# A change to a kernel

A Trainium2 kernel in raw Bass. Each change is traced through the code before it is run; then its result is given, and at the end why.

## The inputs

From the reference program:

~~~python
D_MODEL = 1024
BATCH = 1
SEQ = 256
DEPTH = 2
HEAD_DIM = 64
N_HEADS_DIFF = 4
N_HEADS_DIL = 6
N_HEADS_MOBA = 6
N_HEADS_MIX = N_HEADS_DIFF + N_HEADS_DIL + N_HEADS_MOBA
MIX_WIDTH = N_HEADS_MIX * HEAD_DIM
DIFF_HALF = HEAD_DIM // 2
ROPE_THETA = 500000.0
ROPE_FRACTION = 4
DILATED_PAIRS = ((128, 1), (512, 4), (2048, 16))
MOBA_BLOCK = 256
MOBA_TOPK = 3
MOBA_Q_CHUNK = 64
Q_BLOCK = 128
MEM_LEN = 256
N_HEADS_MEM = 4
MEM_WIDTH = N_HEADS_MEM * HEAD_DIM
D_FF = -(-(8 * D_MODEL) // (3 * 256)) * 256
EPS = 1e-6
kernel_name = "hymba_style_diff_dilated_moba_hybrid"
_drawn_inputs = setup_inputs
def setup_inputs(seed: int = 0) -> dict:
    key = jax.random.key(seed)
    ks = iter(jax.random.split(key, 40))
    def nrm(shape, scale):
        return jax.random.normal(next(ks), shape, dtype=jnp.float32) * scale
    def gain(shape):
        return 1.0 + nrm(shape, 0.02)
    L = DEPTH
    return {
        "x": nrm((BATCH, SEQ, D_MODEL), 1.0),
        "mem": nrm((BATCH, MEM_LEN, D_MODEL), 1.0),
        "positions": jnp.broadcast_to(jnp.arange(SEQ, dtype=jnp.int32)[None, :], (BATCH, SEQ)),
        "norm_mix": gain((L, D_MODEL)),
        "w_in": nrm((L, D_MODEL, 3 * MIX_WIDTH), D_MODEL ** -0.5),
        "qn_diff": gain((L, DIFF_HALF)),
        "kn_diff": gain((L, DIFF_HALF)),
        "lambda_q1": nrm((L, DIFF_HALF), 0.1),
        "lambda_k1": nrm((L, DIFF_HALF), 0.1),
        "lambda_q2": nrm((L, DIFF_HALF), 0.1),
        "lambda_k2": nrm((L, DIFF_HALF), 0.1),
        "subln_diff": gain((L, HEAD_DIM)),
        "qn_dil": gain((L, HEAD_DIM)),
        "kn_dil": gain((L, HEAD_DIM)),
        "qn_moba": gain((L, HEAD_DIM)),
        "kn_moba": gain((L, HEAD_DIM)),
        "w_out": nrm((L, MIX_WIDTH, D_MODEL), MIX_WIDTH ** -0.5),
        "norm_cross": gain((L, D_MODEL)),
        "norm_mem": gain((L, D_MODEL)),
        "w_mq": nrm((L, D_MODEL, MEM_WIDTH), D_MODEL ** -0.5),
        "w_mkv": nrm((L, D_MODEL, 2 * MEM_WIDTH), D_MODEL ** -0.5),
        "qn_mem": gain((L, HEAD_DIM)),
        "kn_mem": gain((L, HEAD_DIM)),
        "w_mo": nrm((L, MEM_WIDTH, D_MODEL), MEM_WIDTH ** -0.5),
        "norm_ffn": gain((L, D_MODEL)),
        "w_gate_up": nrm((L, D_MODEL, 2 * D_FF), D_MODEL ** -0.5),
        "w_down": nrm((L, D_FF, D_MODEL), D_FF ** -0.5),
    }
def setup_inputs(seed=0):
    import zlib
    import numpy as np
    out = dict(_drawn_inputs(seed))
    spreads = {}
    factors = {'norm_mix': 2.747,
     'qn_diff': 6.413,
     'kn_diff': 6.077,
     'lambda_q1': 8.0,
     'subln_diff': 4.376,
     'qn_dil': 8.0,
     'kn_dil': 8.0,
     'qn_moba': 8.0,
     'kn_moba': 8.0,
     'norm_cross': 8.0,
     'norm_mem': 8.0,
     'qn_mem': 8.0,
     'kn_mem': 8.0,
     'norm_ffn': 2.97}
    for name, (base, spread) in spreads.items():
        noise = np.random.default_rng([zlib.crc32(name.encode()), seed]).standard_normal(out[name].shape)
        drawn = base * np.exp(spread * noise) if base else spread * noise
        out[name] = __import__('jax').numpy.asarray(drawn.astype(out[name].dtype))
    for name, factor in factors.items():
        out[name] = (out[name] * factor).astype(out[name].dtype)
    return out
~~~

## The kernel

This version passes the check below. Parts that the changes do not touch are left out, as marked.

~~~python
import math
from contextlib import ExitStack
import numpy as np
import concourse.bass as bass
from concourse import mybir
P = 128
F32 = mybir.dt.float32
F32R = mybir.dt.float32r
I32 = mybir.dt.int32
ALU = mybir.AluOpType
ACT = mybir.ActivationFunctionType
AX_X = mybir.AxisListType.X
D = 1024
SEQ = 256
DEPTH = 2
HD = 64
HEADS = 16
DIFF, DIL, MOBA = 4, 6, 6
MEM_HEADS = 4
MEM_W = MEM_HEADS * HD
# ... lines 21 to 23 left out
T = SEQ // P
# ... lines 25 to 38 left out
SOFTMAXES = [(h, (h % 2) * HD + a * 32, 32) for h in range(DIFF) for a in range(2)]
SOFTMAXES += [(h, (h % 2) * HD, HD) for h in range(DIFF, HEADS)]
NS = len(SOFTMAXES)
# ... lines 42 to 49 left out
        self.sem, self.per_layer = sem, per_layer
    def at(self, layer, k):
        return layer * self.per_layer + k
def trunk(nc, x, mem, w, gains, consts, out):
    with ExitStack() as ctx:
        def sb(name, shape, dt=F32):
            return ctx.enter_context(nc.sbuf_tensor(name, shape, dt))
        def signal(name, per_layer=1):
            return Signal(ctx.enter_context(nc.semaphore(name)), per_layer)
# ... lines 59 to 63 left out
        both = sb("both", [P, 2, KC, SEQ], F32R)
        thi, tlo = both[:, 0], both[:, 1]
        mhi, mlo = (sb(n, [P, KC, SEQ], F32R) for n in ("mhi", "mlo"))
        qkv = sb("qkv", [P, T, 3 * D])
        qT_at = nc.sbuf_base
        qT = sb("qT", [P, KC, SEQ])
        kT = sb("kT", [P, KC, SEQ])
        hhi = nc.alloc_sbuf_tensor_at("hhi", [P, KC, SEQ], F32R, offset=qT_at)
        hlo = nc.alloc_sbuf_tensor_at("hlo", [P, KC, SEQ], F32R, offset=qT_at + 4 * KC * SEQ)
        sq = sb("sq", [P, T * D])
        prob = [sq[:, 512 * b:512 * b + 512] for b in range(4)]
# ... lines 75 to 77 left out
        kvm = sb("kvm", [P, T, 2 * MEM_W])
        kmT = sb("kmT", [P, 2, SEQ])
        qm = sb("qm", [P, T, MEM_W])
        qmT = sb("qmT", [P, 2, SEQ])
        om = sb("om", [P, T, MEM_W])
        ahi = [sb(f"ahi{b}", [P, SEQ], F32R) for b in range(2)]
        alo = [sb(f"alo{b}", [P, SEQ], F32R) for b in range(2)]
# ... lines 85 to 89 left out
        rs_diag = qkv[:, 1, 0:SEQ]
        rs_row = qkv[:, 1, SEQ:2 * SEQ]
        m_probT = [qkv[:, 0, 512 * i:512 * i + 512] for i in range(4)]
# ... lines 93 to 132 left out
        nm = sb("nm", [P, NS, T])
        zs = sb("zs", [P, NS, T])
        rz = sb("rz", [P, HEADS, T])
        lam_z = sb("lam_z", [P, 2, T])
        var_x = sb("var_x", [P, T])
        qscale = sb("qscale", [P, T, MEM_HEADS])
        ps = ctx.enter_context(nc.psum_tensor("ps", [P, 8, 512], F32))
        def banks(a, b):
            return ps[:, a:b, :].rearrange("p b n -> p (b n)")
        def quarter(a, q):
            t, h = divmod(q, 2)
# ... lines 144 to 202 left out
        pT_out = signal("pT_out", HEADS)
        pv = signal("pv", HEADS)
        o_read = signal("o_read", 1)
        kmT_ps, kmT_out = signal("kmT_ps", 1), signal("kmT_out", 1)
        qmT_ps, qmT_out = signal("qmT_ps", T), signal("qmT_out", T)
# ... lines 208 to 214 stand in the diff
        gu_done = signal("gu_done", FCH + 1)
        gate_done = signal("gate_done", FCH)
        silu_done = signal("silu_done", FCH)
        glu = signal("glu", FCH)
        act_hi = signal("act_hi", FCH)
# ... lines 220 to 225 left out
        dve_chain = signal("dve_chain")
        pool_chain = signal("pool_chain")
        def rotary(part, rot, scratch):
# ... lines 229 to 233 left out
            cos, sin = (tab[:, part, i, :, at:at + 2 * half].unsqueeze(2).to_broadcast((P, T, groups, 2 * half))
# ... lines 235 to 242 left out
        def raw_level(layer, u, pair=0):
# ... lines 244 to 249 left out
        def fill(u, pair=0):
            return u // RING + pair
        def used_before(layer, u, pair=0):
            return used[u % RING].at(layer, fill(u, pair))
        def used_after(layer, u, pair=0):
            return used[u % RING].at(layer, fill(u, pair) + 1)
        def row_gains(layer, u):
            if not U_MKV <= u < U_OUT:
                return [(slice(0, 2048 if u // 2 != U_MQ // 2 else 4 * MEM_W), None)]
            return [(slice(512 * k, 512 * k + 512), g_rows[:, layer, G_MEM, 4 * (u - U_MKV) + k:4 * (u - U_MKV) + k + 1])
                    for k in range(4)]
        def chunk_of_x(layer, b, q, k):
            t, h = divmod(q, 2)
# ... lines 263 to 276 left out
        def _(sp):
            x_in = x.rearrange("b (t p) d -> p (b t) d", p=P)
            def x_quarter(q):
                t, h = divmod(q, 2)
# ... lines 281 to 339 left out
        def _(pool):
            links = [0]
            def link(ins):
                links[0] += 1
                ins.then_inc(pool_chain.sem, 1)
                pool.wait_ge(pool_chain.sem, links[0])
            def angles():
# ... lines 347 to 353 left out
                for i, quarter in ((0, 0.25), (1, 0.0)):
                    ins = pool.tensor_scalar(turns[:, i], ang[:, i], 1.0 / (2.0 * math.pi), quarter, ALU.mult, ALU.add)
                link(ins)
                link(pool.tensor_scalar(turns, turns, magic, None, ALU.add))
                link(pool.tensor_scalar(turns, turns, -magic, None, ALU.add))
# ... lines 359 to 363 left out
                for n in range(len(TWO_PI)):
                    link(pool.tensor_tensor(flat, flat, two_pi[n], ALU.add))
                link(pool.tensor_scalar(ang[:, 0], ang[:, 0], math.pi / 2, None, ALU.add))
# ... lines 367 to 378 left out
            def norm_heads(y, gain, ready):
                link(pool.tensor_tensor(h_root[:], h_var[:], minus_half[:], ALU.pow))
                r = h_root[:].rearrange("p (t h) -> p t h", t=T).unsqueeze(3).to_broadcast((P, T, 4, HD))
                link(pool.tensor_tensor(y, y, r, ALU.mult))
                pool.tensor_tensor(y, y, gain.unsqueeze(1).unsqueeze(1).to_broadcast((P, T, 4, HD)), ALU.mult)\
# ... lines 384 to 436 left out
        def _(act):
# ... lines 438 to 440 left out
            def split_hi(layer, u, pair=0):
# ... lines 442 to 458 left out
                for cols, gain in row_gains(layer, u):
                    if gain is None:
                        ins = act.activation(whi[s][:, cols], raw[s][:, cols], ACT.Copy)
                    else:
                        ins = act.activation(whi[s][:, cols], raw[s][:, cols], ACT.Copy, scale=gain)
                ins.then_inc(hi_done[s].sem, 1)
            def x_hi(layer, b, q):
# ... lines 466 to 468 left out
                for k in range(4):
                    c, tok, gain = chunk_of_x(layer, b, q, k)
                    ins = act.activation(thi[:, c, tok], ps[:, X_BANKS[b][q], k * P:(k + 1) * P], ACT.Copy, scale=gain)
                ins.then_inc(t_hi.sem, 1)
            def mem_hi(q):
                act.wait_ge(m_ps.sem, q + 1)
                act.activation(quarter(mhi, q), bank_as_chunks(MEM_BANKS[q]), ACT.Copy).then_inc(m_hi.sem, 1)
            def squares_of_x(layer, n, t):
# ... lines 477 to 481 left out
                ins = act.activation(sq[:, t * D:(t + 1) * D], xs[:, t, :], ACT.Square,
                                     accum_out=ss[:, t:t + 1])
                if n == 1 or t == T - 1:
                    ins.then_inc(ss_done.sem, 1)
            for layer in range(DEPTH):
                if layer == 0:
# ... lines 488 to 494 left out
                    act.dma_start(small[:].rearrange("p l n -> p (l n)"),
                                  gains["small"].to_broadcast((P, DEPTH * N_SMALL))).then_inc(s_small.sem, 16)
# ... lines 497 to 502 left out
                def chunk_out(i, t):
# ... lines 504 to 510 left out
                    act.activation(qkv[:, t, 512 * c:512 * c + 512], ps[:, proj_bank(i, t), :], ACT.Copy,
                                   scale=rs[:, 0, t:t + 1]).then_inc(proj_out.sem, 1)
# ... lines 513 to 518 left out
                def qkT_out(e):
# ... lines 520 to 522 left out
                    if e % 2:
                        ins = act.activation(dst[:, j:j + 2, :].rearrange("p k n -> p (k n)"), ps[:, bank, :], ACT.Copy)
                    elif e == 0:
                        ins = act.activation(dst[:, j:j + 2, :].rearrange("p k n -> p (k n)"), ps[:, bank, :], ACT.Copy,
                                             scale=k_col[:, layer, 0:1])
                    else:
                        for n in range(2):
                            ins = act.activation(dst[:, j + n, :], ps[:, bank, SEQ * n:SEQ * n + SEQ], ACT.Copy,
                                                 scale=k_col[:, layer, 1 + n:2 + n])
                    ins.then_inc(qkT_act.sem, 1)
                def exps(n):
                    act.wait_ge(nmax.sem, nmax.at(layer, n + 1))
                    for t, (a, b) in enumerate(((0, P), (P, 3 * P))):
                        ins = act.activation(prob[n % 4][:, a:b], prob[n % 4][:, a:b], ACT.Exp,
                                             bias=nm[:, n, t:t + 1], scale=-1.0,
                                             accum_out=zs[:, n, t:t + 1])
                    ins.then_inc(probs.sem, 1)
                def probT_out(m):
# ... lines 541 to 543 left out
                    act.activation(probT[m % 3], ps[:, 2, 0:384], ACT.Copy).then_inc(pT_out.sem, 1)
                def square_sub():
                    act.wait_ge(o_read.sem, o_read.at(layer, 1))
                    act.activation(om[:], heads[:, :, 0:DIFF * HD], ACT.Square).then_inc(sub_sq.sem, 1)
                def square_keys():
                    act.wait_ge(reduced.sem, reduced.at(layer, 4))
                    act.activation(sqc[:, :, 0:MEM_W], kvm[:, :, 0:MEM_W], ACT.Square).then_inc(km_sq.sem, 1)
                def heads_hi(e):
# ... lines 552 to 555 left out
                    act.activation(hhi[:, H_CHUNKS[e]:H_CHUNKS[e] + 2, :].rearrange("p k n -> p (k n)"), ps[:, H_BANKS[e], :],
                                   ACT.Copy).then_inc(h_hi.sem, 1)
                def mkv_tile(t):
# ... lines 559 to 564 left out
                    act.activation(kvm[:, t, :], ps[:, MKV_BANKS[t], :], ACT.Copy, scale=mem_r[:, t:t + 1])\
                       .then_inc(mkv_out.sem, 1)
                for g in range(6, LAST + 1):
# ... lines 568 to 605 left out
                    if layer == 0 and g == MEM_SQ_AT:
                        act.wait_ge(s_mem.sem, 16)
                        act.wait_ge(ss_done.sem, 1)
                        for t in range(T):
                            ins = act.activation(sq[:, t * D:(t + 1) * D], mem_sb[:, t, :], ACT.Square,
                                                 accum_out=mem_ss[:, t:t + 1])
                        ins.then_inc(s_memss.sem, 1)
                    if layer == 0 and g == LAM_AT + 3:
                        act.wait_ge(s_lam.sem, 1)
                        act.activation(lam_exp[:], lam_dot[:], ACT.Exp).then_inc(s_lam.sem, 1)
                heads_hi(3)
                act.wait_ge(kmT_ps.sem, kmT_ps.at(layer, 1))
                act.activation(kmT[:].rearrange("p j n -> p (j n)"), ps[:, 3, :], ACT.Copy)\
# ... lines 619 to 624 left out
                def query_out(t):
# ... lines 626 to 629 left out
                    act.activation(qm[:, t, :], ps[:, QM_BANKS[t], 0:MEM_W], ACT.Copy).then_inc(mq_out.sem, 1)
                def queryT_out(t):
                    act.wait_ge(qmT_ps.sem, qmT_ps.at(layer, t + 1))
                    act.activation(qmT[:, :, t * P:(t + 1) * P], ps[:, MEM_T_BANKS[t], 0:SEQ].rearrange("p (j n) -> p j n", j=2),
                                   ACT.Copy).then_inc(qmT_out.sem, 1)
                def mem_exps(i):
                    t, j = divmod(i, 2)
# ... lines 637 to 649 stand in the diff
                queryT_out(0)
                x_hi(layer, X_CROSS, 3)
                mem_exps(0)
                mem_exps(1)
                query_out(1)
                act.wait_ge(m_pT_ps.sem, m_pT_ps.at(layer, 1))
                act.activation(m_probT[0], ps[:, M_PT_BANKS[0], :], ACT.Copy).then_inc(m_pT_act.sem, 1)
                queryT_out(1)
                split_hi(layer, U_MO)
# ... lines 659 to 672 stand in the diff
                    squares_of_x(layer, 2, t)
                split_hi(layer, U_FFN + 2)
                def small_step(pair, b):
                    act.wait_ge(used[(U_FFN + b) % RING].sem, used_after(layer, U_FFN + b, pair))
                    if not_first(pair):
                        act.wait_ge(gu_done.sem, gu_done.at(layer, pair * 2 + b - 1))
                    act.activation(small_gu[b], gu_banks(b, 1), ACT.Copy).then_inc(small_out.sem, 1)
# ... lines 680 to 703 left out
                def small_half(j):
# ... lines 705 to 709 left out
                    act.activation(small_gu[1][:, j, :], ps[:, 2 + j, 256:512], ACT.Copy).then_inc(small_out.sem, 1)
# ... lines 711 to 716 left out
        def _(dve):
            links = [0]
            def link(ins):
                links[0] += 1
                ins.then_inc(dve_chain.sem, 1)
                dve.wait_ge(dve_chain.sem, links[0])
# ... lines 723 to 732 left out
            def rsqrt(n):
                v, h, y, t = (a[:, 0:n] for a in (nv, nh, ny, nt))
                dve.tensor_scalar(h, v, -0.5, None, ALU.mult)
                link(dve.tensor_scalar(y.bitcast(I32), v.bitcast(I32), -0.5, 1597463007.0, ALU.mult, ALU.add))
                for _ in range(3):
                    link(dve.tensor_tensor(t, y, h, ALU.mult))
                    link(dve.tensor_tensor(t, t, y, ALU.mult))
                    link(dve.scalar_tensor_tensor(y, t, 1.5, y, ALU.add, ALU.mult))
            def minus_rsqrt(n, out):
                v, h, y, t = (a[:, 0:n] for a in (nv, nh, ny, nt))
                dve.tensor_scalar(h, v, 0.5, None, ALU.mult)
                link(dve.tensor_scalar(y.bitcast(I32), v.bitcast(I32), -0.5, 1597463007.0, ALU.mult, ALU.add))
                for step in range(3):
                    link(dve.tensor_tensor(t, y, h, ALU.mult))
                    link(dve.tensor_tensor(t, t, y, ALU.mult))
                    if step < 2:
                        link(dve.scalar_tensor_tensor(y, t, -1.5, y, ALU.add, ALU.mult))
                    else:
                        link(dve.scalar_tensor_tensor(out, t.rearrange("p (t g) -> p t g", t=T), -1.5,
                                                      y.rearrange("p (t g) -> p t g", t=T), ALU.add, ALU.mult))
            def mean_eps(dst, sums, width):
                link(dve.tensor_scalar(dst, sums, 1.0 / width, EPS, ALU.mult, ALU.add))
# ... lines 755 to 760 left out
            def ask_roots_of_x(layer, norm):
                dve.wait_ge(ss_done.sem, ss_done.at(layer, (1, None, 4)[norm]))
                ask_root(dve.tensor_scalar(nv[:, 0:T], ss[:], 1.0 / D, EPS, ALU.mult, ALU.add))
# ... lines 764 to 766 left out
            def x_lo(layer, b, q):
                dve.wait_ge(t_hi.sem, t_hi.at(layer, 4 * b + place_of_x(layer, b, q) + 1))
                for k in range(4):
                    c, tok, gain = chunk_of_x(layer, b, q, k)
                    ins = dve.scalar_tensor_tensor(tlo[:, c, tok], ps[:, X_BANKS[b][q], k * P:(k + 1) * P], gain,
                                                   thi[:, c, tok].bitcast(F32), ALU.mult, ALU.subtract)
# ... lines 773 to 779 left out
            def per_head(r, heads):
                return r.unsqueeze(3).to_broadcast((P, T, heads, HD))
            def add_to_x(layer, stage, t, bank, scale=None, columns=(0, 1)):
                for c in columns:
# ... lines 784 to 789 left out
                    if scale is None:
                        ins = dve.tensor_tensor(xs[:, t, cols], ps[:, bank(t, c), :], xs[:, t, cols], ALU.add)
                    else:
                        ins = dve.scalar_tensor_tensor(xs[:, t, cols], ps[:, bank(t, c), :], scale[:, t:t + 1],
                                                       xs[:, t, cols], ALU.mult, ALU.add)
                    ins.then_inc(x_new.sem, 1)
            def lambdas():
                dve.wait_ge(s_small.sem, 16)
                for i in range(2):
                    for l in range(DEPTH):
                        link(dve.tensor_tensor_reduce(nt[:, 0:32], lam_in[2 * i][:, l, :], lam_in[2 * i + 1][:, l, :],
                                                      1.0, 0.0, ALU.mult, ALU.add, lam_dot[:, i, l:l + 1]))
# ... lines 802 to 806 left out
            def lambda_ends():
                dve.wait_ge(s_lam.sem, 2)
                link(dve.tensor_tensor(neg_lam[:], lam_exp[:, 1, :], lam_exp[:, 0, :], ALU.subtract))
                for l in range(DEPTH):
                    ins = dve.tensor_scalar(neg_lam[:, l:l + 1], neg_lam[:, l:l + 1], -lam_init(l), None, ALU.add)
# ... lines 812 to 815 left out
            for layer in range(DEPTH):
                if layer == 0:
# ... lines 818 to 822 left out
                    for k in range(4):
# ... lines 824 to 826 left out
                        elif k == 2:
# ... lines 828 to 843 left out
                def reduce_squares(e):
# ... lines 845 to 847 left out
                    dve.tensor_reduce(g32[:, part, :, 0:512 // w], sqc[:].rearrange("p t (g w) -> p t g w", w=w), AX_X,
                                      ALU.add).then_inc(reduced.sem, 1)
# ... lines 850 to 872 left out
                def norm_k(half):
# ... lines 874 to 877 left out
                    if half == 0:
                        dve.tensor_scalar(v[:, :, 0:8], sums[:, :, 0:8], 1.0 / 32, EPS, ALU.mult, ALU.add)
                        two = sums[:, :, 8:16].rearrange("p t (g w) -> p t g w", w=2)
                        link(dve.tensor_tensor(v[:, :, 8:12], two[:, :, :, 0], two[:, :, :, 1], ALU.add))
# ... lines 882 to 887 left out
                    if half == 0:
                        z = y[:, :, 0:256].rearrange("p t (g w) -> p t g w", w=32)
                        dve.tensor_tensor(z, z, r[:, :, 0:8].unsqueeze(3).to_broadcast((P, T, 8, 32)), ALU.mult)
# ... lines 891 to 894 left out
                    dve.tensor_tensor(z, z, r.unsqueeze(3).to_broadcast((P, T, w, HD)), ALU.mult).then_inc(scaled.sem, 1)
                def rope_k(half):
                    dve.wait_ge(s_tab.sem, s_tab.at(layer, 1))
                    dve.wait_ge(scaled.sem, scaled.at(layer, 2 * half + 1))
                    for i, rot in enumerate(ROT[half]):
# ... lines 900 to 903 left out
                        ins = dve.tensor_tensor(v[:, :, :, hi], m[0][:, :, :, hi], m[1][:, :, :, lo], ALU.add)
# ... lines 905 to 918 left out
                def mask_max(n):
# ... lines 920 to 927 left out
                    for t, (a, b) in enumerate(((0, P), (P, 3 * P))):
                        scale = -float(rows) ** -0.5 if kind else q_root[:, t, n:n + 1]
                        ins = dve.tensor_tensor_reduce(prob[n % 4][:, a:b], ps[:, n % 2, a:b], masks[:, kind, a:b],
                                                       scale, -3.0 * NEG, ALU.add, ALU.min,
                                                       nm[:, n, t:t + 1])
                    ins.then_inc(nmax.sem, 1)
                def combine(h):
                    n = 2 * h
                    dve.wait_ge(probs.sem, probs.at(layer, n + 2))
                    link(dve.reciprocal(lam_z[:, 0, :], zs[:, n + 1, :]))
                    link(dve.scalar_tensor_tensor(lam_z[:, 1, :], lam_z[:, 0, :], neg_lam[:, layer:layer + 1],
                                                  zs[:, n, :], ALU.mult, ALU.mult))
                    p1, p2 = prob[n % 4], prob[(n + 1) % 4]
                    for t, (a, b) in enumerate(((0, P), (P, 3 * P))):
                        ins = dve.scalar_tensor_tensor(p1[:, a:b], p2[:, a:b], lam_z[:, 1, t:t + 1], p1[:, a:b],
                                                       ALU.mult, ALU.add)
                    ins.then_inc(combined.sem, 1)
                def diff_out():
                    dve.wait_ge(pv.sem, pv.at(layer, DIFF))
                    r = rz[:, 0:DIFF, :]
                    link(dve.reciprocal(r, zs[:, 0:2 * DIFF:2, :]))
# ... lines 949 to 951 left out
                def variance(squares, done):
                    dve.wait_ge(squares[0].sem, squares[0].at(layer, 1))
                    link(dve.tensor_reduce(h_sums[:], squares[1], AX_X, ALU.add))
                    dve.tensor_scalar(h_var[:], h_sums[:], 1.0 / HD, EPS, ALU.mult, ALU.add).then_inc(done.sem, 1)
                def sub_norm():
                    variance((sub_sq, by_head(om[:], DIFF)), sub_var)
                def divide(m):
                    n = m + DIFF
                    dve.wait_ge(probs.sem, probs.at(layer, n + 1))
                    link(dve.reciprocal(rz[:, m, :], zs[:, n, :]))
                    for t, (a, b) in enumerate(((0, P), (P, 3 * P))):
                        ins = dve.tensor_scalar(prob[n % 4][:, a:b], prob[n % 4][:, a:b], rz[:, m, t:t + 1], None, ALU.mult)
# ... lines 964 to 970 left out
                def add_out0(c, t):
# ... lines 972 to 976 left out
                    dve.tensor_tensor(xs[:, t, cols], ps[:, OUT0_BANKS[2 * c + t], :], xs[:, t, cols], ALU.add)\
                       .then_inc(out0_added.sem, 1)
                def mem_keys():
                    dve.wait_ge(heads_ready.sem, heads_ready.at(layer, 1))
                    variance((km_sq, by_head(sqc[:, :, 0:MEM_W], MEM_HEADS)), km_var)
                for g in range(6, LAST + 1):
# ... lines 983 to 1002 left out
                    if layer == 0 and g == MEM_ROOT_AT:
                        dve.wait_ge(s_memss.sem, 1)
                        ask_root(dve.tensor_scalar(nv[:, 0:T], mem_ss[:], 1.0 / D, EPS, ALU.mult, ALU.add))
# ... lines 1006 to 1032 left out
                def squares_of_second_tile():
                    dve.wait_ge(x_new.sem, x_new.at(layer, 4))
                    dve.tensor_tensor_reduce(sq[:, D:2 * D], xs[:, 1, :], xs[:, 1, :], 1.0, 0.0, ALU.mult, ALU.add, ss[:, 1:2])\
                       .then_inc(ss_done.sem, 1)
                def ask_q(t):
                    dve.wait_ge(ss_done.sem, ss_done.at(layer, t + 2))
                    dve.tensor_scalar(var_x[:, t:t + 1], ss[:, t:t + 1], EPS / D, EPS * EPS, ALU.mult, ALU.add)
                    dve.wait_ge(mq_out.sem, mq_out.at(layer, t + 1))
                    link(dve.tensor_tensor(om[:, t, :], qm[:, t, :], qm[:, t, :], ALU.mult))
                    link(dve.tensor_reduce(nh[:, 4 * t:4 * t + 4], om[:, t, :].rearrange("p (h d) -> p h d", d=HD), AX_X,
                                           ALU.add))
                    ask_root(dve.tensor_scalar(nv[:, 4 * t:4 * t + 4], nh[:, 4 * t:4 * t + 4], 1.0 / HD, var_x[:, t:t + 1],
                                               ALU.mult, ALU.add))
                def take_q(t):
                    take_root()
                    link(dve.tensor_scalar(qscale[:, t, :], ny[:, 4 * t:4 * t + 4], float(HD) ** -0.5, None, ALU.mult))
                def mem_max(i):
                    t, j = divmod(i, 2)
                    dve.wait_ge(m_scores.sem, m_scores.at(layer, i + 1))
                    link(dve.tensor_reduce(mx[:, j:j + 3:2, t], ps[:, i, :].rearrange("p (g n) -> p g n", g=2),
                                           AX_X, ALU.max))
                def mem_shift(i):
                    t, j = divmod(i, 2)
                    dve.scalar_tensor_tensor(nm[:, j:j + 3:2, t], mx[:, j:j + 3:2, t], -1.0,
                                             qscale[:, t, j:j + 3:2], ALU.mult, ALU.mult).then_inc(m_max.sem, 1)
# ... lines 1058 to 1080 stand in the diff
                    x_lo(layer, X_CROSS, q)
                split_lo(layer, U_MQ)
                add_out(1, (0,))
                split_lo(layer, U_MQ + 1)
                x_lo(layer, X_CROSS, 2)
                ask_q(0)
                add_out(1, (1,))
                mem_max(0)
                take_q(0)
                mem_shift(0)
                mem_max(1)
                mem_shift(1)
                x_lo(layer, X_CROSS, 3)
# ... lines 1094 to 1110 stand in the diff
                add_to_x(layer, 1, 1, lambda t, c: 2 * t + c, columns=(0,))
                x_lo(layer, X_FFN, FFN_ORDER[0])
                add_to_x(layer, 1, 1, lambda t, c: 2 * t + c, columns=(1,))
                for q in FFN_ORDER[1:]:
                    x_lo(layer, X_FFN, q)
# ... lines 1116 to 1123 left out
                dve.tensor_copy(rs_row, ps[:, 4, 0:SEQ]).then_inc(row_out.sem, 1)
                dve.wait_ge(row_out.sem, row_out.at(layer, 1))
                def gate_step(pair, b):
                    f = pair * 2 + b
                    dve.wait_ge(small_out.sem, small_out.at(layer, f + 1))
                    if last_chunk(pair, b):
                        dve.tensor_tensor(gu[1][:, 0, :], ps[:, 2, 0:256], small_gu[1][:, 0, :], ALU.add)\
                           .then_inc(gu_done.sem, 1)
                    else:
                        dve.tensor_tensor(gu[b], gu_banks(b, 0), small_gu[b], ALU.add).then_inc(gu_done.sem, 1)
# ... lines 1134 to 1137 left out
                def glu_step(pair, b):
                    f = pair * 2 + b
                    if last_chunk(pair, b):
                        dve.wait_ge(small_out.sem, small_out.at(layer, FCH + 1))
                        dve.tensor_tensor(gu[1][:, 1, :], ps[:, 3, 0:256], small_gu[1][:, 1, :], ALU.add)\
# ... lines 1143 to 1191 left out
        def _(pe):
            def build_x(layer, b, q):
                t, h = divmod(q, 2)
# ... lines 1195 to 1202 left out
            def products(layer, u, tiles, acc, chunks=4, k0=0, first=False, last=False, built=None, done=True, cols=512):
# ... lines 1204 to 1208 left out
                parts = [(thi, whi), (tlo, whi), (thi, wlo)]
                if 1 in tiles:
                    parts = [(thi, whi), (thi, wlo), (tlo, whi)]
                for part, (x_part, w_part) in enumerate(parts):
                    if x_part is tlo and built is not None:
# ... lines 1214 to 1232 left out
            for layer in range(DEPTH):
# ... lines 1234 to 1236 left out
                def piece(u, t, part, acc, k0, first, last, sources=(thi, tlo), split=None):
# ... lines 1238 to 1255 left out
                    for k in range(4):
# ... lines 1257 to 1260 left out
                        elif first_piece and k == 2:
                            pe.wait_ge(first_hi.sem, 1)
                        elif second and k < 3:
                            pe.wait_ge(second_hi.sem, k + 1)
                        elif first_piece or second:
# ... lines 1266 to 1331 left out
                def transpose_qk(e):
# ... lines 1333 to 1339 left out
                    for b in range(2):
                        if e == 3 and b == 0:
                            pe.wait_ge(nmax.sem, nmax.at(layer, 2 * HALF_DUO))
                        for j in range(2):
                            for t in range(T):
                                a = j * SEQ + t * P
# ... lines 1346 to 1348 left out
                def build_heads(e):
# ... lines 1350 to 1352 left out
                    elif e == 1:
                        pe.wait_ge(h_lo.sem, h_lo.at(layer, 1))
                    for k in range(2):
                        for t in range(T):
                            a = k * SEQ + t * P
# ... lines 1358 to 1360 left out
                def build_mem(q):
# ... lines 1362 to 1364 left out
                    t, h = divmod(q, 2)
# ... lines 1366 to 1369 left out
                def score(d):
                    if d:
                        pe.wait_ge(nmax.sem, nmax.at(layer, 2 * d))
                    for qa, qb, kb, a in ((0, P, P, 0), (P, 2 * P, 2 * P, P)):
                        for n in (2 * d, 2 * d + 1):
                            h, base, rows = SOFTMAXES[n]
                            q, k = qT[base:base + rows, h // 2, qa:qb], kT[base:base + rows, h // 2, 0:kb]
                            ins = pe.matmul(ps[:, n % 2, a:a + kb], q, k, start=True, stop=True)
                    ins.then_inc(scores.sem, 1)
                def transpose_p(m):
# ... lines 1380 to 1386 left out
                    for b in range(3):
                        ins = pe.transpose(ps[:, 2, b * P:(b + 1) * P], prob[n % 4][:, b * P:(b + 1) * P], ident)
# ... lines 1389 to 1403 left out
                def weigh_v_duo(m):
# ... lines 1405 to 1411 left out
                    bank, a = H_BANKS[m // 4], SEQ * (m // 2 % 2)
                    for key, first in ((0, 0), (1, P)):
                        for i in range(2):
                            v = qkv[:, key, 2 * D + (m + i) * HD:2 * D + (m + i + 1) * HD]
                            p = probT[(m + i) % 3][:, 2 * P * key:2 * P * key + SEQ - first]
                            ins = pe.matmul(ps[i * HD:(i + 1) * HD, bank, a + first:a + SEQ], v, p,
# ... lines 1418 to 1420 left out
                for g in range(LAST + 1):
# ... lines 1422 to 1459 left out
                    elif g < FILLERS + 3 * len(OUT1_EARLY):
# ... lines 1461 to 1467 left out
                for j in range(2):
                    for t in range(T):
                        a = j * SEQ + t * P
                        ins = pe.transpose(ps[:, 3, a:a + P], kvm[:, t, j * P:(j + 1) * P], ident)
# ... lines 1472 to 1479 left out
                def transpose_pair(src, t, bank, col, sig):
                    for j in range(2):
                        ins = pe.transpose(ps[:, bank, col + j * P:col + (j + 1) * P], src[:, t, j * P:(j + 1) * P], ident)
                    ins.then_inc(sig.sem, 1)
                def query(t, h):
                    ins = products(layer, U_MQ + h, (t,), lambda t, _: ps[:, QM_BANKS[t], 0:MEM_W], k0=4 * h,
                                   first=h == 0, last=h == 1, done=False, cols=MEM_W,
                                   built=(t_hi, t_lo, 4 * X_CROSS + 2 * t + h + 1))
                    if t == 1:
                        ins.then_inc(used[(U_MQ + h) % RING].sem, 1)
                    elif h == 1:
# ... lines 1491 to 1504 stand in the diff
                        pe.wait_ge(m_pT_act.sem, m_pT_act.at(layer, 1))
# ... lines 1506 to 1526 stand in the diff
                    s = U_MO % RING
                    final = (1, 2)[t]
                    if t == 0:
                        pe.wait_ge(hi_done[s].sem, hi_done[s].at(layer, fill(U_MO) + 1))
                    pe.wait_ge(om_hi.sem, om_hi.at(layer, t + 1))
                    tok = slice(t * P, (t + 1) * P)
                    for c in columns:
                        for part in parts:
                            x_part, w_part = ((thi, whi), (thi, wlo), (tlo, whi))[part]
                            if t == c == 0 and part == 1:
                                pe.wait_ge(lo_done[s].sem, lo_done[s].at(layer, fill(U_MO) + 1))
                            if c == 0 and part == 2:
                                pe.wait_ge(om_lo.sem, om_lo.at(layer, t + 1))
                            for k in range(2):
                                a = k * D + 512 * c
                                ins = pe.matmul(mo_acc(t, c), x_part[:, 4 + k, tok], w_part[s][:, a:a + 512],
# ... lines 1543 to 1557 left out
                transpose_pair(qm, 0, MEM_T_BANKS[0], 0, qmT_ps)
                out1_half(1, 1, 1, 1, (1,))
                out1_half(1, 1, 2, 1)
                pe.wait_ge(kmT_out.sem, kmT_out.at(layer, 1))
                mem_score(0)
                build_x(layer, X_CROSS, 3)
                for h in range(2):
                    query(1, h)
                mem_transpose_p(0)
# ... lines 1567 to 1587 stand in the diff
                output(1, (1,), (0,))
                build_x(layer, X_FFN, 2)
                build_x(layer, X_FFN, 1)
                output(1, (1,), (1, 2))
                def gate_up(pair, b):
                    s = (U_FFN + b) % RING
# ... lines 1594 to 1613 left out
                    for part, chunks in steps if b == 0 else ((part, range(KC)) for part in range(3)):
# ... lines 1615 to 1620 left out
                        w_part, x_part = ((whi, thi), (wlo, thi), (whi, tlo))[part]
# ... lines 1622 to 1632 left out
                def down(pair, b, first=False, last=False):
# ... lines 1634 to 1637 left out
                    for t in range(T):
                        for c in range(2):
                            a = b * D + c * 512
                            acc = ps[:, 4 + 2 * c + t, :]
                            tok = slice(t * P, (t + 1) * P)
                            if last and layer + 1 < DEPTH and t == c == 1:
                                build_x(layer + 1, X_MIX, 0)
                            pe.matmul(acc, ahi[b][:, tok], whi[s][:, a:a + 512], start=first, stop=False)
                            pe.matmul(acc, ahi[b][:, tok], wlo[s][:, a:a + 512], start=False, stop=False)
                            ins = pe.matmul(acc, alo[b][:, tok], whi[s][:, a:a + 512], start=False, stop=last)
# ... lines 1648 to 1652 left out
                pe.matmul(ps[:, 4, 0:SEQ], ones[:], rs_diag, start=True, stop=True).then_inc(row_ps.sem, 1)
# ... lines 1654 to 1698 left out
MEM_T_BANKS = (5, 7)
# ... lines 1700 to 1729 left out
def mask_table():
    q = np.arange(SEQ)[:, None]
    k = np.arange(SEQ)[None, :]
# ... lines 1733 to 1785 left out
~~~

## The check

Each version is built for the chip and then run in the instruction-level simulator with its race detector on. The run must end, and the outputs must be finite and agree with the reference within bounds. A version can fail by a data race, a semaphore race, a deadlock, NaN or inf, wrong values, a read of memory that it has not written, or a refusal by the build. The simulator fills memory that was never written with NaN and refuses most reads of bytes that still belong to an earlier tile. The race detector takes semaphore waits and drains, with what follows from them, as order. Queue order serves between TensorE's matmuls and transposes, except in the row-tile case below; on another engine it does not order a compute instruction's write after an earlier compute instruction's read, whatever the distance. It also counts as data races, when nothing orders them, two engines on one PSUM bank and 32-partition quadrant, reads included; two matmuls from different row tiles of one tiling mode into one bank and quadrant; and two Pool instructions in which different Q7 cores both read or both write the same 16 partitions, the cores being counted from each operand's start partition. A wait on an engine's compute instruction covers its earlier compute instructions. Most reads of SBUF or PSUM bytes last written under another tensor's name are refused, padding included.

## Change 1, to the kernel above

~~~diff
--- before.py
+++ after.py
@@ -208,7 +208,7 @@
         m_scores, m_max, m_probs = (signal(n, 4) for n in ("m_scores", "m_max", "m_probs"))
         m_pT_act, m_pT_dve = signal("m_pT_act", 1), signal("m_pT_dve", 3)
         m_pT_ps, m_pv = (signal(n, 4) for n in ("m_pT_ps", "m_pv"))
-        om_ready, omT_ps, om_hi, om_lo = (signal(n, T) for n in ("om_ready", "omT_ps", "om_hi", "om_lo"))
+        om_ready, omT_ps, om_scaled, om_hi, om_lo = (signal(n, T) for n in ("om_ready", "omT_ps", "om_scaled", "om_hi", "om_lo"))
         diag_ready, row_ps, row_out = (signal(n, 1) for n in ("diag_ready", "row_ps", "row_out"))
         gate_half = signal("gate_half")
         small_out = signal("small_out", FCH + 1)
@@ -637,13 +637,9 @@
                     act.wait_ge(m_max.sem, m_max.at(layer, i + 1))
                     for g in (j, j + 2):
                         a = 256 * (g // 2)
-                        if t == 0:
-                            ins = act.activation(prob[i][:, a:a + 256], ps[:, i, a:a + 256], ACT.Exp,
-                                                 bias=nm[:, g, t:t + 1], scale=qscale[:, t, g:g + 1],
-                                                 accum_out=zs[:, g, t:t + 1])
-                        else:
-                            ins = act.activation(prob[i][:, a:a + 256], ps[:, i, a:a + 256], ACT.Exp,
-                                                 bias=nm[:, g, t:t + 1], scale=qscale[:, t, g:g + 1])
+                        ins = act.activation(prob[i][:, a:a + 256], ps[:, i, a:a + 256], ACT.Exp,
+                                             bias=nm[:, g, t:t + 1], scale=qscale[:, t, g:g + 1],
+                                             accum_out=zs[:, g, t:t + 1])
                     ins.then_inc(m_probs.sem, 1)
                 x_hi(layer, X_CROSS, 2)
                 query_out(0)
@@ -659,14 +655,14 @@
                 mem_exps(2)
                 mem_exps(3)
                 def heads_of_memory_hi(t):
-                    act.wait_ge(omT_ps.sem, omT_ps.at(layer, t + 1))
+                    act.wait_ge(om_scaled.sem, om_scaled.at(layer, t + 1))
                     act.activation(thi[:, 4:6, t * P:(t + 1) * P],
-                                   ps[:, MEM_T_BANKS[t], SEQ:2 * SEQ].rearrange("p (j n) -> p j n", j=2), ACT.Copy)\
+                                   ps[:, MEM_T_BANKS[t], 0:SEQ].rearrange("p (j n) -> p j n", j=2), ACT.Copy)\
                         .then_inc(om_hi.sem, 1)
                 heads_of_memory_hi(0)
                 split_hi(layer, U_FFN)
+                heads_of_memory_hi(1)
                 split_hi(layer, U_FFN + 1)
-                heads_of_memory_hi(1)
                 for q in FFN_ORDER:
                     x_hi(layer, X_FFN, q)
                 for t in range(T):
@@ -1058,23 +1054,22 @@
                 def mem_probT(i):
                     dve.wait_ge(m_pT_ps.sem, m_pT_ps.at(layer, i + 1))
                     dve.tensor_copy(m_probT[i], ps[:, M_PT_BANKS[i], :]).then_inc(m_pT_dve.sem, 1)
-                def mem_sums(i):
-                    t, j = divmod(i, 2)
-                    dve.wait_ge(m_probs.sem, m_probs.at(layer, i + 1))
-                    link(dve.tensor_reduce(zs[:, j:j + 3:2, t], prob[i].rearrange("p (g n) -> p g n", g=2), AX_X,
-                                           ALU.add))
-                def mem_out(t):
+                def mem_rz(t):
                     dve.wait_ge(m_probs.sem, m_probs.at(layer, 2 * t + 2))
                     link(dve.reciprocal(rz[:, 0:MEM_HEADS, t], zs[:, 0:MEM_HEADS, t]))
+                    dve.tensor_copy(om[:, t, :].rearrange("p (h d) -> p h d", d=HD),
+                                    rz[:, 0:MEM_HEADS, t].unsqueeze(2).to_broadcast((P, MEM_HEADS, HD))).then_inc(om_ready.sem, 1)
+                def mem_rz_rows(t):
+                    dve.wait_ge(omT_ps.sem, omT_ps.at(layer, t + 1))
+                    link(dve.tensor_copy(om[:, t, :], ps[:, 2 * t, 0:SEQ]))
+                def mem_out(t):
                     dve.wait_ge(m_pv.sem, m_pv.at(layer, 2 * t + 2))
-                    dve.tensor_tensor(om[:, t, :].rearrange("p (h d) -> p h d", d=HD),
-                                      ps[:, MEM_T_BANKS[t], 0:MEM_W].rearrange("p (h d) -> p h d", d=HD),
-                                      rz[:, 0:MEM_HEADS, t].unsqueeze(2).to_broadcast((P, MEM_HEADS, HD)), ALU.mult)\
-                       .then_inc(om_ready.sem, 1)
+                    heads_of_t = ps[:, MEM_T_BANKS[t], 0:SEQ]
+                    dve.tensor_tensor(heads_of_t, heads_of_t, om[:, t, :], ALU.mult).then_inc(om_scaled.sem, 1)
                 def mem_lo(t):
                     dve.wait_ge(om_hi.sem, om_hi.at(layer, t + 1))
                     tok = slice(t * P, (t + 1) * P)
-                    dve.tensor_tensor(tlo[:, 4:6, tok], ps[:, MEM_T_BANKS[t], SEQ:2 * SEQ].rearrange("p (j n) -> p j n", j=2),
+                    dve.tensor_tensor(tlo[:, 4:6, tok], ps[:, MEM_T_BANKS[t], 0:SEQ].rearrange("p (j n) -> p j n", j=2),
                                       thi[:, 4:6, tok].bitcast(F32), ALU.subtract).then_inc(om_lo.sem, 1)
                 add_out(0, (0, 1))
                 for q in range(2):
@@ -1094,17 +1089,19 @@
                 squares_of_second_tile()
                 ask_q(1)
                 mem_probT(1)
+                mem_rz(0)
                 mem_max(2)
                 take_q(1)
                 mem_shift(2)
                 mem_max(3)
                 mem_shift(3)
+                mem_rz_rows(0)
                 mem_out(0)
                 mem_probT(2)
                 mem_lo(0)
                 mem_probT(3)
-                mem_sums(2)
-                mem_sums(3)
+                mem_rz(1)
+                mem_rz_rows(1)
                 mem_out(1)
                 mem_lo(1)
                 add_to_x(layer, 1, 0, lambda t, c: 2 * t + c)
@@ -1491,14 +1488,13 @@
                         ins.then_inc(mq_sum.sem, 1)
                 def mem_score(t):
                     pe.wait_ge(qmT_out.sem, qmT_out.at(layer, t + 1))
-                    for j in range(2):
-                        for i in (2 * t, 2 * t + 1):
-                            base = (i % 2) * HD
+                    for i in (2 * t, 2 * t + 1):
+                        base = (i % 2) * HD
+                        for j in range(2):
                             ins = pe.matmul(ps[:, i, 256 * j:256 * j + 256],
                                             qmT[base:base + HD, j, t * P:(t + 1) * P], kmT[base:base + HD, j, :],
                                             start=True, stop=True)
-                            if j == 1:
-                                ins.then_inc(m_scores.sem, 1)
+                        ins.then_inc(m_scores.sem, 1)
                 def mem_transpose_p(i):
                     pe.wait_ge(m_probs.sem, m_probs.at(layer, i + 1))
                     if i == 2:
@@ -1506,21 +1502,20 @@
                     for a in range(0, 512, P):
                         ins = pe.transpose(ps[:, M_PT_BANKS[i], a:a + P], prob[i][:, a:a + P], ident)
                     ins.then_inc(m_pT_ps.sem, 1)
-                def mem_weigh_v(i, pairs=(0, 1)):
-                    if i == 0 and pairs[0] == 0:
+                def mem_weigh_v_duo(t):
+                    if t == 0:
                         pe.wait_ge(m_pT_act.sem, m_pT_act.at(layer, 1))
-                    elif i:
-                        pe.wait_ge(m_pT_dve.sem, m_pT_dve.at(layer, i))
-                    t = i // 2
-                    for pair in pairs:
-                        g = i % 2 + 2 * pair
+                    pe.wait_ge(m_pT_dve.sem, m_pT_dve.at(layer, 2 * t + 1))
+                    for j in range(2):
                         for k in range(T):
-                            a = (g // 2) * 256 + k * P
-                            ins = pe.matmul(ps[:, MEM_T_BANKS[t], g * HD:(g + 1) * HD], m_probT[i][:, a:a + P],
-                                            kvm[:, k, MEM_W + g * HD:MEM_W + (g + 1) * HD],
-                                            start=(k == 0), stop=(k == T - 1))
-                    if pairs[-1]:
-                        ins.then_inc(m_pv.sem, 1)
+                            for i in range(2):
+                                g = 2 * j + i
+                                v = kvm[:, k, MEM_W + g * HD:MEM_W + (g + 1) * HD]
+                                ins = pe.matmul(ps[i * HD:(i + 1) * HD, MEM_T_BANKS[t], j * P:(j + 1) * P], v,
+                                                m_probT[2 * t + i][:, 256 * j + k * P:256 * j + (k + 1) * P],
+                                                start=(k == 0), stop=(k == T - 1))
+                                if j == k == 1:
+                                    ins.then_inc(m_pv.sem, 1)
                 def mo_acc(t, c):
                     return ps[:, 2 * t + c, :]
                 def output(t, columns, parts):
@@ -1567,21 +1562,18 @@
                 mem_transpose_p(1)
                 pe.wait_ge(mq_out.sem, mq_out.at(layer, 2))
                 transpose_pair(qm, 1, MEM_T_BANKS[1], 0, qmT_ps)
-                mem_weigh_v(0, (0,))
                 mem_score(1)
-                mem_weigh_v(0, (1,))
-                mem_weigh_v(1)
+                pe.wait_ge(om_ready.sem, om_ready.at(layer, 1))
+                transpose_pair(om, 0, 0, 0, omT_ps)
+                mem_weigh_v_duo(0)
                 warm_up(3, M_PT_BANKS[0])
                 mem_transpose_p(2)
-                pe.wait_ge(om_ready.sem, om_ready.at(layer, 1))
-                transpose_pair(om, 0, MEM_T_BANKS[0], SEQ, omT_ps)
                 mem_transpose_p(3)
                 output(0, (0, 1), (0, 2))
-                mem_weigh_v(2)
-                mem_weigh_v(3)
+                mem_weigh_v_duo(1)
                 output(0, (0,), (1,))
                 pe.wait_ge(om_ready.sem, om_ready.at(layer, 2))
-                transpose_pair(om, 1, MEM_T_BANKS[1], SEQ, omT_ps)
+                transpose_pair(om, 1, 2, 0, omT_ps)
                 output(0, (1,), (1,))
                 output(1, (0,), (0, 1, 2))
                 build_x(layer, X_FFN, 0)
~~~

### Trace

1. The hunks, in order.
- Signals: adds `om_scaled`, T=2 per layer.
- `mem_exps`: t=1 also writes `zs[:, g, 1]` through `accum_out`.
- `heads_of_memory_hi`: waits `om_scaled`, reads columns 0:256 of banks 5/7; call (1) moves ahead of `split_hi(layer, U_FFN + 1)`.
- DVE helpers: `mem_sums` removed; `mem_rz` broadcasts `rz` into `om`; `mem_rz_rows` copies bank 2t into `om`; `mem_out` scales bank 5/7 in place; `mem_lo` reads 0:256.
- DVE order: the new calls are placed.
- `mem_score`: loops swapped, i outer.
- `mem_weigh_v_duo`: transposed product, two column tiles of bank `MEM_T_BANKS[t]`.
- PE order: `om` transposes go to banks 0 and 2.

2. Counts per layer. `m_scores`: one per i, two calls, 4. `m_pv`: `j == k == 1` for i=0,1, two calls, 4; `mem_out` waits 2 and 4. `om_ready`, `omT_ps`, `om_scaled`: 2 each. `m_pT_dve` waits are 2t+1 = 1 and 3, against `signal("m_pT_dve", 3)`. Each semaphore has one incrementing engine, so every wait has one meaning.

3. Values of the duo. lhsT `v` is [128 keys, 64], rhs is [128 keys, 128 tokens], and the output is partitions 64i:64i+64, columns 128j:128j+128. Score bank 2t+i holds, at columns 256j, `qmT` partitions 64i of chunk j, which is head 2j+i = g. `prob[2t+i]` block `256*j + k*P` is that head's key tile k, and the transpose keeps block positions. The output has the layout of the old transposed `om`: feature 64i+d of chunk j. `transpose_pair(om, t, 2t, 0, ...)` puts rz of head 2j+p//64 at partition p, column 128j+token, the same layout. The product in `mem_out` lines up.

4. Do the interleaved groups clear each other's bits? The Trainium skill, "PSUM — Partial Sum Buffer", states that a start clears the bank only on the quadrants written. Order: j0k0i0 (start, quadrants 0-1), j0k0i1 (start, quadrants 2-3), j0k1i0, j0k1i1 accumulate, then j=1 starts after j=0 is finished. Both use K=128 from partition 0, so they differ in column tile only. The sums are intact.

5. Row tiles in `mem_score`. Bank i is written only from base `(i % 2) * HD`, before and after the swap: bank 0 base 0, bank 1 base 64, bank 2 base 0, bank 3 base 64. The new transposes into banks 0 and 2 use all 128 rows, a different tiling mode, and follow waits covering the scores (steps 6, 8). No two row tiles of one mode share a bank.

6. Bank 0, t=0. Readers of the scores: `mem_max(0)` and `mem_exps(0)`. `mem_rz(0)` waits `m_probs` 2, which follows `m_max` 2, then increments `om_ready` 1, which PE waits before the transpose. `mem_rz_rows(0)` waits `omT_ps` 1. The next PE write is `output(0, (0, 1), (0, 2))` to `mo_acc(0, 0)` = bank 0, behind `om_hi` 1, behind `om_scaled` 1, from `mem_out(0)`, issued after the linked copy. Ordered. `warm_up(3, M_PT_BANKS[0])` and `mem_transpose_p(2)` run unordered with that copy; the values of `M_PT_BANKS` are left out, so a clash with bank 0 cannot be shown.

7. `om[:, t, :]`. `ask_q(t)` writes and reads it through `link`s before `mem_rz(t)`. PE reads after `om_ready`; `mem_rz_rows` overwrites after `omT_ps`; `mem_out` reads after the `link`. `rz` is read after the linked reciprocal. `zs[:, 0:4, t]`: g = 0,2 and 1,3 are written by `mem_exps(2t)`, `mem_exps(2t+1)`, covered by `m_probs` 2t+2. The removed `mem_sums` waits (3, 4) are subsumed by `mem_rz(1)` waiting 4.

8. Bank 2, t=1. `om_ready` 2 follows `m_probs` 4, so `mem_exps(2)` and `mem_max(2)` are done before the transpose. The later write is `output(1, (0,), ...)` to `mo_acc(1, 0)` = bank 2, behind `om_hi` 2, `om_scaled` 2 and the linked `mem_rz_rows(1)`. Between them `output(0, (1,), (1,))` writes bank 1 only. Closed by `pe.wait_ge(om_hi.sem, om_hi.at(layer, t + 1))`.

9. Bank 5. Earlier reader: `queryT_out(0)`, waited by `mem_score(0)` via `qmT_out` 1. The duo writes, `mem_out(0)` waits `m_pv` 2, ACT waits `om_scaled` 1, `mem_lo(0)` waits `om_hi` 1: one engine at a time. Bank 7: `mem_score(1)` waits `qmT_out` 2 before `mem_weigh_v_duo(1)`; the same chain follows with values 4, 2, 2.

10. Does the later duo leave a probT bank exposed? `mem_weigh_v_duo(0)` waits `m_pT_act` 1 and `m_pT_dve` 1 before `warm_up` and `mem_transpose_p(2)`, as much as the removed `mem_weigh_v(0)` and `(1)` supplied at that point. `mem_score(1)` loses the `m_pT_act` 1 wait of `mem_weigh_v(0, (0,))`, but waits `qmT_out` 2, and ACT issues `queryT_out(1)` after the `m_probT[0]` copy, so that wait covers it. `mem_transpose_p(3)` loses the `om_ready` 1 wait directly before it, but that wait now stands earlier on PE. The old `om_ready` 1 also covered `mem_max(3)`; `m_probs` 4 covers it through `m_max` 4.

11. Legality of `dve.tensor_tensor(heads_of_t, heads_of_t, om[:, t, :], ALU.mult)`. One tensor input is PSUM, one SBUF; the output is fp32 PSUM. The PSUM page of the Trainium skill allows one PSUM tensor input and 4-byte writes. Duo operands are F32 `kvm` and `qkv` views, and outputs start at partitions 0 and 64, legal column positions. All 128 partitions × 256 columns of banks 5/7 are written by the duo before the read.

12. Cycle? DVE: `mem_rz(0)` needs `m_probs` 2, which ACT gives before `query_out(1)`. `mem_max(2)` needs `m_scores` 3, and `mem_score(1)` precedes PE's `om_ready` 1 wait. `mem_rz_rows(0)`, `mem_out(0)` need the transpose and duo(0), which need `mem_probT(1)`, already issued. `mem_probT(2)` needs `mem_exps(2)`, `m_max` 3, issued. `mem_lo(0)` needs `om_hi` 1; ACT reaches it after `mem_exps(3)` (`m_max` 4) with `om_scaled` 1 available. PE `output(0, ...)` part 2 needs `om_lo` 1, then duo(1) needs `m_pT_dve` 3, which needs only `mem_transpose_p(3)`. `output(0, (0,), (1,))` needs `lo_done` of `U_MO`; the place of that `split_lo` is left out. `mem_rz(1)` precedes PE's `om_ready` 2 wait, and `mem_out(1)` finds `m_pv` 4 already issued. ACT's `split_hi(layer, U_FFN)` waits are left out and keep their position between hi(0) and hi(1). The printed waits form no loop.

13. Moving `heads_of_memory_hi(1)` up: it writes `thi[:, 4:6, 128:256]`, last read by `query(1, h)`, which precedes duo(1) on PE and so `m_pv` 4 and `om_scaled` 2. A wait on `om_hi` 2 no longer covers `split_hi(layer, U_FFN + 1)`; consumers of `whi` wait `hi_done`.

14. Weighing. No printed access is unordered, the counts match, and the layouts agree. The riskiest new access is the DVE read of bank 2t in `mem_rz_rows` against the `mo_acc` matmuls, closed by the `om_hi` wait in `output` through `om_scaled`. The residual risk lies in the unprinted `M_PT_BANKS`. The version is expected to pass.

Verdict before the run: it passes the check (chance of passing: 77 in 100).

### Result

The version passed the check. It also gave the right result on a Trainium2 chip.

## Why change 1 passed

A near version failed with a data race:

~~~text
PsumBankConflict: PSUM bank conflict (core 0): DVE READ(ps) and the earlier PE WRITE(ps) both use PSUM bank 5, partitions 0-31, and nothing orders them: the earlier instruction is PE instruction #732 and engine DVE is only synchronized with PE instructions through #725.
Prior Instruction I-3650 :  PE Matmult out=[dt.float32@ps_set+2688:[[4096, 64], [1, 128]]] in=[dt.float32@qkv_set+384:[[6144, 128], [1, 128]], dt.float32@kvm_set+896:[[1024, 128], [1, 64]]] start_tensor_calc=False stop_tensor_calc=True tile_size=(128, 64) tile_position=(0, 0)  update:S[m_pv]++1
[cut]
~~~

From that version to this one:

~~~diff
--- before.py
+++ after.py
@@ -1062,5 +1062,5 @@
                 def mem_rz_rows(t):
                     dve.wait_ge(omT_ps.sem, omT_ps.at(layer, t + 1))
-                    link(dve.tensor_copy(om[:, t, :], ps[:, MEM_T_BANKS[t], SEQ:2 * SEQ]))
+                    link(dve.tensor_copy(om[:, t, :], ps[:, 2 * t, 0:SEQ]))
                 def mem_out(t):
                     dve.wait_ge(m_pv.sem, m_pv.at(layer, 2 * t + 2))
@@ -1565,5 +1565,5 @@
                 mem_score(1)
                 pe.wait_ge(om_ready.sem, om_ready.at(layer, 1))
-                transpose_pair(om, 0, MEM_T_BANKS[0], SEQ, omT_ps)
+                transpose_pair(om, 0, 0, 0, omT_ps)
                 mem_weigh_v_duo(0)
                 warm_up(3, M_PT_BANKS[0])
@@ -1574,5 +1574,5 @@
                 output(0, (0,), (1,))
                 pe.wait_ge(om_ready.sem, om_ready.at(layer, 2))
-                transpose_pair(om, 1, MEM_T_BANKS[1], SEQ, omT_ps)
+                transpose_pair(om, 1, 2, 0, omT_ps)
                 output(0, (1,), (1,))
                 output(1, (0,), (0, 1, 2))
~~~

The weakest place is the DVE read in `mem_rz_rows`, which waits only on `omT_ps` while PE goes straight from `transpose_pair(om, 0, ...)` into `mem_weigh_v_duo(0)`. The Trainium skill, "PSUM — Partial Sum Buffer", gives the rule: two engines on one bank and quadrant collide even at different columns. The lines that keep it right are `transpose_pair(om, 0, 0, 0, omT_ps)` and `ps[:, 2 * t, 0:SEQ]`: the read is in bank 0, the duo writes bank 5.

The near version put the transpose in `MEM_T_BANKS[0]`, columns `SEQ:2 * SEQ`. Its message names bank 5, partitions 0-31, and a PE matmul of 64 partitions reading `kvm` and `qkv` with `update:S[m_pv]++1`: the `j == k == 1`, i=0 matmul of `mem_weigh_v_duo(0)`, whose offset 2688 is 5 × 512 + 128. The message does not print the DVE instruction, but its counts name it: #732 is the seventh of the duo's eight matmuls, so #725 is the last transpose before them, the one that raises `omT_ps`. The DVE read that waits on `omT_ps` is `mem_rz_rows(0)`, issued before `mem_out(0)` waits on `m_pv`. The columns are disjoint, 128:256 against 256:512, and the bank is shared. Message and page agree.

In the original kernel, the DVE read of those columns, `mem_lo(0)`, followed `mem_out(0)` and its `m_pv` wait. In this version bank 0 is written next by `output`, behind `om_hi`, `om_scaled` and the linked copy.

The trace in hindsight. Steps 6, 8 and 9 decided it: the copy reads banks 0 and 2, and every read of banks 5 and 7 after the duo's writes follows `m_pv`. Steps 6 and 14 left the unprinted `M_PT_BANKS` open; step 12 rested on the left-out place of a `split_lo` and the left-out waits of `split_hi`, step 13 on `hi_done` waits that are partly left out. The pass settles that neither `warm_up` nor `mem_transpose_p(2)` conflicts with the bank 0 copy and that no cycle forms.

To carry over. When a new VectorE or ScalarE read of PSUM waits only on the matmul that produced its columns, list the TensorE writes issued after that matmul and check that none lands in the same bank and quadrant before the read is covered; disjoint columns give no protection.
